# A change to a kernel

A Trainium2 kernel in raw Bass. Each change is traced through the code before it is run; then its result is given, and at the end why.

## The inputs

From the reference program:

~~~python
D_MODEL = 1024
BATCH = 1
SEQ = 256
DEPTH = 2
P_DIM = 256
D_FF = 2816
ML_HEADS = 4
ML_QK_DIM = 64
ML_V_DIM = 128
ML_CHUNK = 64
SW_Q_HEADS = 8
SW_KV_HEADS = 2
SW_HEAD_DIM = 64
WINDOW = 128
REL_BUCKETS = 32
REL_MAX_DIST = 128
EPS = 1e-6
ML_QK_W = ML_HEADS * ML_QK_DIM
ML_V_W = ML_HEADS * ML_V_DIM
SW_Q_W = SW_Q_HEADS * SW_HEAD_DIM
SW_KV_W = SW_KV_HEADS * SW_HEAD_DIM
SPLITS = (ML_QK_W, ML_QK_W, ML_V_W, ML_V_W, ML_HEADS, ML_HEADS, SW_Q_W, SW_KV_W, SW_KV_W, D_MODEL, D_MODEL)
D_IN = 2 * ML_QK_W + 2 * ML_V_W + 2 * ML_HEADS + SW_Q_W + 2 * SW_KV_W + 2 * D_MODEL
D_MIX = D_MODEL
D_CONV = D_MIX // 4
D_POOL = D_MIX // 4
D_ATTN = D_MIX // 2
N_HEADS = 4
HEAD_DIM = D_ATTN // (2 * N_HEADS)
V_DIM = 2 * HEAD_DIM
CONV_WIDTH = 31
POOL_WINDOWS = (2, 4, 8, 16)
N_POOL_GROUPS = len(POOL_WINDOWS)
POOL_GROUP_DIM = D_POOL // N_POOL_GROUPS
D_FF_2 = 256 * ((8 * D_MODEL // 3 + 255) // 256)
D_IN_2 = 2 * D_CONV + D_POOL + 3 * D_ATTN
Q_BLOCK = 128
def setup_inputs(seed=0):
    out = dict(first_inputs(seed))
    for name, value in second_inputs(seed + 1).items():
        if name != "x":
            out[name + "_2"] = value
    return out
def setup_inputs(seed=0):
    import zlib
    import numpy as np
    out = dict(_drawn_inputs(seed))
    spreads = {}
    factors = {'b_igate': 64.0,
     'q_norm': 5.946,
     'k_norm': 4.553,
     'sinks': 8.0,
     'ple_norm': 3.219,
     'ffn1_norm_2': 4.734,
     'mix_norm_2': 2.669,
     'conv_dw_bias_2': 4.148,
     'conv_ln_gain_2': 7.411,
     'conv_ln_bias_2': 7.102,
     'q_norm_2': 5.892,
     'k_norm_2': 5.709,
     'lambda_q1_2': 5.548,
     'lambda_k1_2': 3.854,
     'attn_subln_2': 5.222,
     'ffn2_norm_2': 6.426}
    for name, (base, spread) in spreads.items():
        noise = np.random.default_rng([zlib.crc32(name.encode()), seed]).standard_normal(out[name].shape)
        drawn = base * np.exp(spread * noise) if base else spread * noise
        out[name] = __import__('jax').numpy.asarray(drawn.astype(out[name].dtype))
    for name, factor in factors.items():
        out[name] = (out[name] * factor).astype(out[name].dtype)
    return out
~~~

## The kernel

This version passes the check below. Parts that the changes do not touch are left out, as marked.

~~~python
import math
from contextlib import ExitStack
import numpy as np
import concourse.bass as bass
from concourse import mybir
F32 = mybir.dt.float32
F32R = mybir.dt.float32r
BF16 = mybir.dt.bfloat16
ALU = mybir.AluOpType
ACT = mybir.ActivationFunctionType
AXX = mybir.AxisListType.X
P = 128
# ... lines 13 to 116 left out
def program(nc, d, out):
    ctx = ExitStack()
    with ctx:
# ... lines 120 to 306 left out
        def tensor(pe, w):
# ... lines 308 to 475 left out
            def mixer1(s, i, n, m, u0):
# ... lines 477 to 513 left out
                def logits(t, i0, bs):
                    nk = P if t == 0 else 2 * P
                    per = 512 // nk
                    w.wait_ge(*at("kT", i))
                    for k in range(i0 // 2, (i0 + per - 1) // 2 + 1):
                        w.wait_ge(*at("sqT", i, k))
                    for par in range(2):
                        fill(bs[par])
                    for c in range(i0, i0 + per):
                        for par in range(2):
                            rows = slice(64 * par, 64 * par + 64)
                            g = (2 * c + par) // 4
                            ins = pe.matmul(pb[bs[par]][:, (c - i0) * nk:(c - i0 + 1) * nk],
                                            sqT[rows, c, t * P:(t + 1) * P], kT1[rows, g, 0:nk], start=True, stop=True)
                            if c == i0 + per - 1:
                                ins.then_inc(*up("win_p", i, t, i0, par))
                    for par in range(2):
                        empties[bs[par]] = ("logit", i, t, i0, par)
# ... lines 532 to 581 left out
                    empties[b] = ("rec_v", i, t, "h", h0)
                def turn_hA(t, b):
                    w.wait_ge(*at("hA", i, t))
                    transposed(b, [qk[:, t, c * P:(c + 1) * P] for c in range(4)], "hat", i, t)
                    empties[b] = ("hal", i, t)
                emptied = ["qk", "skv", "sq", "mv", "mo", "g00", "g01", "g10", "g11"]
                def job(k, t):
                    group, j = divmod(k, 4)
                    ncols = 264 if group == 1 else 512
                    b0 = 2 * (group % 2)
                    unit_job(u0 + k, t, 2, (t, b0 + t, 0, ncols), XTh, XTl, [(2 * j, 0), (2 * j + 1, ncols)],
                             x_ready(n), j == 0, j == 3)
                    empties[b0 + t] = (emptied[group], i, t)
                def a_ready(c, t):
                    w.wait_ge(*at("hal", i, t))
                def b_ready(c, t):
                    w.wait_ge(*at("hbl", i, t))
                def m_ready(c, t):
                    w.wait_ge(*at("ml", i, c))
                def turn_mixed(c):
                    b = MIXED[c]
                    fill(b)
                    for t in range(2):
                        w.wait_ge(*at("m", i, t, c // 4))
                        ins = pe.transpose(pb[b][:, t * P:(t + 1) * P], gab[:, 1, t, c * P:(c + 1) * P], ident[:, :])
                    ins.then_inc(*up("mt", i, c))
                    empties[b] = ("ml", i, c)
                def a_job(c, j):
                    unit_job(u0 + 36 + c, j, 4, WIDE[j], HTh, HTl, [(c, 0)], a_ready, c == 0, c == 3)
                    empties[WIDE[j][1]] = ("a", i, WIDE[j][0], j // 2)
                def b_job(k, t):
                    h, j = divmod(k, 2)
                    unit_job(u0 + 40 + k, t, 2, (t, 4 + OB[t][h], 0, 512), HTh, HTl, [(4 + 2 * j, 0), (5 + 2 * j, 512)],
                             b_ready, j == 0, j == 1)
                    empties[4 + OB[t][h]] = ("b", i, t, h)
                def out(c, j):
                    unit_job(u0 + 44 + c, j, 4, WIDE[j], XTh, XTl, [(c, 0)], m_ready, c == 0, False)
                job(0, 0)
                turn_x(n, 4)
                turn_x(n, 6)
                turn_x(n, 5)
                turn_x(n, 7)
                job(0, 1)
                job(1, 0)
                job(1, 1)
                job(2, 0)
                job(2, 1)
                job(3, 0)
                job(3, 1)
                job(4, 0)
                job(4, 1)
                job(5, 0)
                job(5, 1)
                job(6, 0)
                job(6, 1)
                job(7, 0)
                job(7, 1)
                job(8, 0)
                job(8, 1)
                job(9, 0)
                job(9, 1)
                job(10, 0)
                job(10, 1)
                job(11, 0)
                job(11, 1)
                job(12, 0)
                turn_gates(7)
                turn_qk(0, 4)
                turn_qk(1, 5)
                job(12, 1)
                job(13, 0)
                job(13, 1)
                job(14, 0)
                job(14, 1)
                job(15, 0)
                job(15, 1)
                turn_sq(0, 6)
                turn_sq(1, 5)
                turn_k(4)
                job(16, 0)
# ... lines 662 to 670 stand in the diff
                job(19, 0)
                job(19, 1)
                job(20, 0)
                job(20, 1)
                job(21, 0)
                scores(0, (7, 4))
                scores(2, (5, 6))
                job(21, 1)
                job(22, 0)
                job(22, 1)
                job(23, 0)
                recall(1, 0, 5)
                recall(0, 2, 4)
                recall(0, 0, 7)
                recall(1, 2, 6)
                job(23, 1)
                job(24, 0)
                job(24, 1)
                job(25, 0)
                job(25, 1)
                job(26, 0)
                job(26, 1)
                job(27, 0)
                job(27, 1)
                turn_pr(0, 0, 7)
                turn_pr(0, 1, 4)
                job(28, 0)
                job(28, 1)
                job(29, 0)
                job(29, 1)
                job(30, 0)
                job(30, 1)
                turn_pr(1, 0, 5)
                turn_pr(1, 1, 6)
                job(31, 0)
                job(31, 1)
                job(32, 0)
                job(32, 1)
                job(33, 0)
                turn_pr(1, 3, 5)
                turn_pr(1, 2, 4)
                job(33, 1)
                values(0, 6)
                turn_hA(1, 4)
                values(1, 5)
                turn_hA(0, 7)
                job(34, 0)
                job(34, 1)
                job(35, 0)
                job(35, 1)
                a_job(0, 0)
                a_job(0, 1)
                a_job(0, 2)
                a_job(0, 3)
                a_job(1, 0)
                a_job(1, 1)
                a_job(1, 2)
                a_job(1, 3)
                a_job(2, 0)
                a_job(2, 1)
                a_job(2, 2)
                a_job(2, 3)
                a_job(3, 0)
                a_job(3, 1)
                a_job(3, 2)
                a_job(3, 3)
                b_job(0, 0)
                b_job(0, 1)
                b_job(1, 0)
                b_job(1, 1)
                b_job(2, 0)
                b_job(2, 1)
                turn_mixed(0)
                turn_mixed(1)
                turn_mixed(2)
                turn_mixed(3)
                b_job(3, 0)
                b_job(3, 1)
                out(0, 0)
                out(0, 1)
# ... lines 751 to 804 left out
            def mixer2(s, i, n, m, u0):
# ... lines 806 to 827 left out
                def logits(t, h0, bs):
                    w.wait_ge(*at("qT", i, h0 // 2))
                    w.wait_ge(*at("kT2", i, h0 // 2))
                    for c in range(2):
                        fill(bs[c])
                    for h in (h0, h0 + 1):
                        for c in range(2):
                            rows = slice(64 * c, 64 * c + 64)
                            ins = pe.matmul(pb[bs[c]][:, (h - h0) * S:(h - h0 + 1) * S],
                                            qT2[rows, h, t * P:(t + 1) * P], kT2[rows, h, :], start=True, stop=True)
                            if h > h0:
                                ins.then_inc(*up("map_p", i, t, h0, c))
                    for c in range(2):
                        empties[bs[c]] = [("map_v", i, t, h, c) for h in (h0, h0 + 1)]
# ... lines 842 to 860 left out
                    w.wait_ge(*at("yn", i, t))
                    transposed(b, [y[:, t, 512 + c * P:512 + (c + 1) * P] for c in range(4)], "yt", i, t)
                    empties[b] = ("yl", i, t)
                def pooled(j, b):
                    for t in range(2):
                        w.wait_ge(*at("upl", i, t))
                    w.wait_ge(*at("Pg"))
                    fill(b)
                    for g in (2 * j, 2 * j + 1):
                        for c in range(2):
                            for part in (uph, upl):
                                ins = pe.matmul(pb[b][0:64, (g % 2) * S:(g % 2 + 1) * S], part[:, c, g * 64:(g + 1) * 64],
                                                Pg[:, g, c, :], start=c == 0 and part is uph,
                                                stop=c == 1 and part is upl)
                    ins.then_inc(*up("pool_p", i, j))
                    empties[b] = ("dT", i, j)
                def pool_groups(b):
                    for j in range(2):
                        w.wait_ge(*at("dT", i, j))
                    w.wait_ge(*at("wg", i))
                    fill(b)
                    for g in range(4):
                        ins = pe.matmul(pb[b][64 * (g % 2):64 * (g % 2) + 64, (g // 2) * S:(g // 2 + 1) * S],
                                        wg[0:64, g, :], dT[:, g // 2, g % 2, :], start=True, stop=True)
                    ins.then_inc(*up("pool_p", i, "y"))
                    empties[b] = [("pool_l", i, c) for c in range(2)]
                groups = [(0, 4, 512, 2, 0, "z"), (4, 4, 512, 2, 2, "qn"), (8, 4, 512, 2, 0, "kn"),
                          (12, 2, 256, 4, 2, "upl"), (14, 4, 512, 2, 0, "v")]
                def job(k, t):
                    for k0, count, ncols, per, b0, emptied in groups:
                        if k0 <= k < k0 + count:
                            j = k - k0
                            unit_job(u0 + k, t, 2, (t, b0 + t, 0, ncols), XTh, XTl,
                                     [(per * j + c, c * ncols) for c in range(per)], x_ready(n), j == 0, j == count - 1)
                            empties[b0 + t] = (emptied, i, t)
                def y_ready(c, t):
                    if c < 2:
                        w.wait_ge(*at("conv_l", i))
                    elif c < 4:
                        w.wait_ge(*at("pool_l", i, c - 2))
                    else:
                        w.wait_ge(*at("yl", i, t))
                def out(k, j):
                    unit_job(u0 + k, j, 4, WIDE[j], HTh, HTl, [(OUT2[k - 18], 0)], y_ready, k == 18, False)
                job(0, 0)
                turn_x(n, 6)
                turn_x(n, 4)
                turn_x(n, 5)
                turn_x(n, 7)
                job(0, 1)
                job(1, 0)
                job(1, 1)
                job(2, 0)
                job(2, 1)
                job(3, 0)
                job(3, 1)
                job(4, 0)
                job(4, 1)
                turn_z(4)
                job(5, 0)
                job(5, 1)
                job(6, 0)
                job(6, 1)
                job(7, 0)
                job(7, 1)
                job(8, 0)
                job(8, 1)
                job(9, 0)
                job(9, 1)
                job(10, 0)
                job(10, 1)
                job(11, 0)
                job(11, 1)
                job(12, 0)
                turn_head("q", q2, 0, 5)
                job(12, 1)
                turn_head("q", q2, 1, 6)
                job(13, 0)
                job(13, 1)
                job(14, 0)
# ... lines 941 to 949 stand in the diff
                job(14, 1)
                job(15, 0)
                job(15, 1)
                job(16, 0)
                job(16, 1)
                job(17, 0)
                job(17, 1)
                out(18, 0)
                out(18, 1)
                turn_maps(0, 2, 6)
                turn_maps(0, 0, 5)
                turn_conv(4)
                out(18, 2)
                values(0, 7)
                turn_maps(1, 2, 6)
                turn_maps(1, 0, 5)
                turn_normed(4)
                out(18, 3)
                out(19, 0)
                out(19, 1)
                values(1, 5)
                out(19, 2)
                out(19, 3)
                out(20, 0)
                out(20, 1)
                out(20, 2)
                turn_y(0, 6)
                out(20, 3)
                out(21, 0)
                out(21, 1)
                turn_y(1, 7)
                out(21, 2)
                out(21, 3)
                out(22, 0)
                out(22, 1)
                out(22, 2)
                out(22, 3)
                out(23, 0)
                out(23, 1)
                out(23, 2)
                out(23, 3)
                tail(u0 + 24, HTh, HTl, [6, 7], y_ready, m)
            def warm_up(k):
                zero = sbuf_s[:, 0, 0, 0:P]
                for _ in range(WARM_UP[k]):
                    pe.matmul(pb[7][:, 0:P], zero, zero, start=True, stop=True)
            w.wait_ge(*at("cold"))
            warm_up(0)
            w.wait_ge(*at("ident"))
            for c in range(2):
                turn_x(0, c)
            warm_up(1)
            for s, (kind, layer, n, m, u0) in enumerate(stages):
                if kind == "ffn":
                    ffn(s, n, m, u0)
                elif kind == "mixer1":
                    mixer1(s, layer, n, m, u0)
                elif kind == "gate":
                    gate(s, layer, n, m, u0)
                else:
                    mixer2(s, layer, n, m, u0)
        def scalar(act, w):
            in_junk = []
            def copy(o, i, scale=1.0):
                return act.activation(o, i, ACT.Copy, scale=scale)
            def split(u):
                if u >= n_units:
                    return
                w.wait_ge(*at(f"raw{u % RAW_SLOTS}", u))
                if followed[u] is not None:
                    w.wait_ge(*at("used", followed[u]))
                c = cols[u]
                copy(high_w(u)[:, 0:c], raw[u % RAW_SLOTS][:, 0:c]).then_inc(*up("hi", u))
            def split_half(u, half):
                w.wait_ge(*at(f"half_in{2 * u + half}"))
                cut = slice(half * 512, half * 512 + 512)
                copy(whi[u][:, cut], raw[u][:, cut]).then_inc(*(up("hi", u) if half else up("hi", u, "a")))
            def step(s, k):
                for u in split_at(s, k):
                    split(u)
# ... lines 1030 to 1113 left out
            def mixer1(s, i, n, m, u0):
# ... lines 1115 to 1125 left out
                def mv_out(t):
                    evict(15, t, "mv", vx[:, t, :, 0:128], headed(pb[2 + t][:, :], 4))
# ... lines 1128 to 1161 left out
                def q_squares(t):
                    w.wait_ge(*at("r", n))
                    w.wait_ge(*ended(u0 + 11, t))
                    act.activation(tmp[:, t, :], pb[t][:, :], ACT.Square, scale=r_of(n)[:, t:t + 1]).then_inc(
                        *up("q_sq", i, t))
                def turned_sq(h, b):
                    w.wait_ge(*at("hcol"))
                    w.wait_ge(*at("sqt_p", i, h))
                    copy(sqT[:, 2 * h:2 * h + 2, :].rearrange("p c t -> p (c t)"), pb[b][:, :], gq).then_inc(
                        *up("sqT", i, h))
                def em_exp():
                    w.wait_ge(*at("gate_v", i, "em"))
                    act.activation(em, em, ACT.Exp).then_inc(*up("em", i))
                def decay_exp(h):
                    w.wait_ge(*at("gate_v", i, "decay", h, 0))
                    w.wait_ge(*at("gate_v", i, "decay", h, 1))
                    act.activation(E[:, h, :], E[:, h, :], ACT.Exp, scale=-1.0).then_inc(*up("E", i, h))
                def sink_exp(t):
                    es = col(i, f"es{t}", 8)
                    w.wait_ge(*at("win_v", i, t, "es"))
                    act.activation(es, es, ACT.Exp).then_inc(*up("es", i, t))
                def exp(t, h):
                    nm, den = col(i, f"nm{t}", 8), col(i, f"den{t}", 8)
                    w.wait_ge(*at("win_v", i, t, "nm"))
                    act.activation(pr_of[t][:, h, :], pr_of[t][:, h, :], ACT.Exp, bias=nm[:, h:h + 1],
                                   accum_out=den[:, h:h + 1]).then_inc(*up("pexp", i, t, h))
                def pr_copy(t, k, b):
                    w.wait_ge(*at("pt_p", i, t, k))
                    copy(flatT[t][:, k * 512:(k + 1) * 512], pb[b][:, :]).then_inc(*up("pt_a", i, t, k))
                def hA_squares(t):
                    w.wait_ge(*at("rec_v", i, t, "h", 0))
                    w.wait_ge(*at("rec_v", i, t, "h", 2))
                    w.wait_ge(*at("q_v", i, "ss"))
                    act.activation(tmp[:, t, :], qk[:, t, :], ACT.Square).then_inc(*up("hA_sq", i, t))
                def high_a(t, b):
                    w.wait_ge(*at("hat", i, t))
                    copy(HTh[:, 0:4, t * P:(t + 1) * P], four(pb[b][:, :])).then_inc(*up("hah", i, t))
                def high_b(t, b):
                    w.wait_ge(*at("hbt", i, t))
                    copy(HTh[:, 4:8, t * P:(t + 1) * P], four(pb[b][:, :])).then_inc(*up("hbh", i, t))
                def high_m(c):
                    w.wait_ge(*at("mt", i, c))
                    copy(XTh[:, c, :], pb[MIXED[c]][:, 0:S]).then_inc(*up("mh", i, c))
                square_x(n, 0)
                high_x(n, 4)
                high_x(n, 5)
                high_x(n, 6)
                high_x(n, 7)
                split(u0 + 1 + AHEAD)
                split(u0 + 0 + AHEAD)
                square_x(n, 1)
                split(u0 + 2 + AHEAD)
                split(u0 + 4 + AHEAD)
                split(u0 + 3 + AHEAD)
                qk_out(0)
                split(u0 + 5 + AHEAD)
                split(u0 + 6 + AHEAD)
                qk_out(1)
                split(u0 + 7 + AHEAD)
                skv_out(0)
                split(u0 + 9 + AHEAD)
                gate_abs()
                gate_exp()
                split(u0 + 8 + AHEAD)
                skv_out(1)
                key_squares()
                gate_ln()
                split(u0 + 10 + AHEAD)
                split(u0 + 11 + AHEAD)
                split(u0 + 12 + AHEAD)
                q_squares(1)
                q_squares(0)
                split(u0 + 13 + AHEAD)
                turned_qk(1, 5)
                split(u0 + 14 + AHEAD)
                split(u0 + 15 + AHEAD)
                turned_qk(0, 4)
                split(u0 + 16 + AHEAD)
                split(u0 + 17 + AHEAD)
                turned_sq(0, 6)
# ... lines 1242 to 1252 stand in the diff
                split(u0 + 20 + AHEAD)
                decay_exp(2)
                decay_exp(0)
                mo_out(0)
                exp(0, 0)
                split(u0 + 23 + AHEAD)
                split(u0 + 22 + AHEAD)
                decay_exp(3)
                split(u0 + 24 + AHEAD)
                exp(0, 4)
                mo_out(1)
                sink_exp(0)
                exp(0, 2)
                exp(0, 7)
                gate_out(0, 0)
                mo_gate()
                exp(0, 5)
                split(u0 + 25 + AHEAD)
                exp(1, 5)
                exp(1, 4)
                exp(0, 1)
                sink_exp(1)
                exp(1, 0)
                exp(1, 3)
                split(u0 + 26 + AHEAD)
                exp(1, 2)
                exp(1, 1)
                hA_squares(1)
                split(u0 + 28 + AHEAD)
                exp(1, 6)
                exp(1, 7)
                gate_out(0, 1)
                pr_copy(0, 1, 4)
                hA_squares(0)
                split(u0 + 27 + AHEAD)
                gate_out(1, 0)
                split(u0 + 30 + AHEAD)
                split(u0 + 29 + AHEAD)
                gate_out(1, 1)
                split(u0 + 34 + AHEAD)
                split(u0 + 31 + AHEAD)
                pr_copy(1, 3, 5)
                pr_copy(1, 1, 6)
                split(u0 + 33 + AHEAD)
                gate_out(2, 0)
                split(u0 + 32 + AHEAD)
                high_a(0, 7)
                high_a(1, 4)
                split(u0 + 35 + AHEAD)
                high_b(0, 6)
                gate_out(3, 0)
                gate_out(2, 1)
                gate_out(3, 1)
                split(u0 + 36 + AHEAD)
                split(u0 + 38 + AHEAD)
                split(u0 + 37 + AHEAD)
                high_b(1, 5)
                split(u0 + 40 + AHEAD)
                split(u0 + 39 + AHEAD)
                split(u0 + 41 + AHEAD)
                split(u0 + 42 + AHEAD)
                split(u0 + 43 + AHEAD)
                high_m(0)
                high_m(3)
                high_m(1)
                high_m(2)
                split(u0 + 44 + AHEAD)
                split(u0 + 45 + AHEAD)
                split(u0 + 46 + AHEAD)
                high_m(4)
                high_m(7)
                split(u0 + 47 + AHEAD)
                high_m(5)
                split(u0 + 48 + AHEAD)
                high_m(6)
                split(u0 + 49 + AHEAD)
                split(u0 + 50 + AHEAD)
                split(u0 + 51 + AHEAD)
                first_four(m)
            def gate(s, i, n, m, u0):
# ... lines 1333 to 1576 left out
        def vector(dve, w):
# ... lines 1578 to 1765 left out
            def mixer1(s, i, n, m, u0):
# ... lines 1767 to 1838 left out
                def logits(t, i0, par, b):
                    nk, j0 = (P, P) if t == 0 else (2 * P, 0)
                    per = 512 // nk
                    h0 = 4 * par + i0
                    w.wait_ge(*at("bias", 7))
                    w.wait_ge(*at("win_p", i, t, i0, par))
                    dve.tensor_tensor(pr_of[t][:, h0:h0 + per, :], pb[b][:, :].rearrange("p (h j) -> p h j", h=per),
                                      bias[:, h0:h0 + per, j0:256], ALU.add).then_inc(*up("logit", i, t, i0, par))
# ... lines 1847 to 1923 left out
                def hA_out(t):
                    w.wait_ge(*at("hA_v", i, t, "n"))
                    w.wait_ge(*at("mo_g", i, t))
                    dve.tensor_tensor(qk[:, t, :], qk[:, t, :], mo[:, t, :], ALU.mult).then_inc(*up("hA", i, t))
                def pr_scale(t, k):
                    n = 4 if t == 0 else 2
                    ps = pr_of[t][:, n * k:n * k + n, :]
                    rec = col(i, f"wrec{t}", 8)[:, n * k:n * k + n]
                    w.wait_ge(*at("win_v", i, t, "rec"))
                    dve.tensor_tensor(ps, ps, rec.unsqueeze(2).to_broadcast([P, n, ps.shape[2]]), ALU.mult).then_inc(
                        *up("prn", i, t, k))
                def low_mix(name, high, t, b, c0):
                    w.wait_ge(*at(high, i, t))
                    dve.tensor_tensor(HTl[:, c0:c0 + 4, t * P:(t + 1) * P], four(pb[b][:, :]),
                                      HTh[:, c0:c0 + 4, t * P:(t + 1) * P].bitcast(F32), ALU.subtract).then_inc(
                        *up(name, i, t))
                def low_a(t, b):
                    low_mix("hal", "hah", t, b, 0)
                def low_b(t, b):
                    low_mix("hbl", "hbh", t, b, 4)
                def gated_a(j):
                    t, b, c0, _ = WIDE[j]
                    gs = gab[:, 0, t, c0:c0 + 512]
                    w.wait_ge(*at(("g00", "g01")[j // 2], i, t))
                    w.wait_ge(*ended(u0 + 39, j))
                    dve.tensor_tensor(gs, gs, pb[b][:, :], ALU.mult).then_inc(*up("a", i, t, j // 2))
                def gated_b(t, h):
                    gs = gab[:, 1, t, h * 512:(h + 1) * 512]
                    w.wait_ge(*at(("g10", "g11")[h], i, t))
                    w.wait_ge(*ended(u0 + 41 + 2 * h, t))
                    dve.tensor_tensor(gs, gs, pb[4 + OB[t][h]][:, :], ALU.mult).then_inc(*up("b", i, t, h))
                def mix(t, h):
                    gs = gab[:, 1, t, h * 512:(h + 1) * 512]
                    w.wait_ge(*at("a", i, t, h))
                    w.wait_ge(*at("b", i, t, h))
                    dve.tensor_tensor(gs, gs, gab[:, 0, t, h * 512:(h + 1) * 512], ALU.add).then_inc(*up("m", i, t, h))
                def low_m(c):
                    w.wait_ge(*at("mh", i, c))
                    dve.tensor_tensor(XTl[:, c, :], pb[MIXED[c]][:, 0:S], XTh[:, c, :].bitcast(F32),
                                      ALU.subtract).then_inc(*up("ml", i, c))
                low_x(n, 7)
                low_x(n, 4)
                low_x(n, 5)
                split(u0 + 0 + AHEAD)
                mean_x(n)
                split(u0 + 2 + AHEAD)
                low_x(n, 6)
                split(u0 + 1 + AHEAD)
                split(u0 + 4 + AHEAD)
                split(u0 + 3 + AHEAD)
                split(u0 + 5 + AHEAD)
                gate_z(1)
                gate_z(0)
                split(u0 + 6 + AHEAD)
                gate_neg()
                split(u0 + 7 + AHEAD)
                gate_one()
                split(u0 + 9 + AHEAD)
                split(u0 + 8 + AHEAD)
                key_sum()
                key_mean()
                key_out(1, 0)
                split(u0 + 10 + AHEAD)
                key_out(1, 1)
                gate_log()
                split(u0 + 12 + AHEAD)
                q_sum()
                q_mean()
                gate_sum(7)
                split(u0 + 11 + AHEAD)
                split(u0 + 14 + AHEAD)
                split(u0 + 13 + AHEAD)
                q_out(0)
                key_out(0, 0)
                q_out(1)
                key_out(0, 1)
                gate_add(7)
                split(u0 + 15 + AHEAD)
                gate_max()
                split(u0 + 16 + AHEAD)
# ... lines 2004 to 2016 stand in the diff
                decay(3, 1)
                gate_em()
                decay(1, 1)
                decay(1, 0)
                decay(2, 0)
                split(u0 + 18 + AHEAD)
                split(u0 + 19 + AHEAD)
                decay(0, 1)
                logits(1, 0, 0, 7)
                logits(1, 2, 1, 6)
                split(u0 + 20 + AHEAD)
                weigh(1, 4)
                weigh(0, 7)
                weigh(2, 5)
                split(u0 + 21 + AHEAD)
                weigh(3, 6)
                window_top(1)
                window_max(1)
                recall_den(0, 2, 4)
                recall_den(0, 0, 7)
                split(u0 + 22 + AHEAD)
                window_neg(1)
                recall_den(1, 0, 5)
                split(u0 + 23 + AHEAD)
                recall_den(1, 2, 6)
                recall_abs(1)
                recall_max(1)
                recall_abs(0)
                recall_inv(1)
                recall_max(0)
                recall_out(1, 2, 6)
                recall_inv(0)
                window_sink(1)
                mo_gain(1)
                recall_out(0, 2, 4)
                recall_out(1, 0, 5)
                split(u0 + 24 + AHEAD)
                window_sum(0)
                window_inv(0)
                pr_scale(0, 0)
                pr_scale(0, 1)
                recall_out(0, 0, 7)
                split(u0 + 25 + AHEAD)
                split(u0 + 26 + AHEAD)
                pr_copy(0, 0, 7)
                hA_sum(0)
                split(u0 + 27 + AHEAD)
                hA_sum(1)
                window_sum(1)
                window_inv(1)
                split(u0 + 28 + AHEAD)
                pr_scale(1, 0)
                pr_scale(1, 1)
                hA_mean(0)
                split(u0 + 29 + AHEAD)
                hA_mean(1)
                pr_scale(1, 2)
                pr_scale(1, 3)
                split(u0 + 30 + AHEAD)
                hA_norm(1)
                mo_gain(0)
                pr_copy(1, 0, 5)
                hA_out(1)
                pr_copy(1, 2, 4)
                hA_norm(0)
                split(u0 + 31 + AHEAD)
                hA_out(0)
                split(u0 + 32 + AHEAD)
                split(u0 + 33 + AHEAD)
                split(u0 + 34 + AHEAD)
                low_a(0, 7)
                low_a(1, 4)
                low_b(0, 6)
                split(u0 + 36 + AHEAD)
                split(u0 + 35 + AHEAD)
                low_b(1, 5)
                split(u0 + 38 + AHEAD)
                split(u0 + 37 + AHEAD)
                gated_a(0)
                split(u0 + 40 + AHEAD)
# ... lines 2097 to 2148 left out
            def mixer2(s, i, n, m, u0):
# ... lines 2150 to 2186 left out
                def biased(t, h, c, b):
                    j = 4 * c + h
                    w.wait_ge(*at("slope"))
                    w.wait_ge(*at("map_p", i, t, h - h % 2, c))
                    dve.tensor_tensor_reduce(pr2[:, t, j, :], pb[b][:, (h % 2) * S:(h % 2 + 1) * S], slope[:, h, t, :],
                                             -1.0, -NEG, ALU.add, ALU.min, col(i, f"nm{t}", 8)[:, j:j + 1]).then_inc(
                        *up("map_v", i, t, h, c))
# ... lines 2194 to 2233 left out
                def pool_mean(j, b):
                    w.wait_ge(*at("pool_p", i, j))
                    w.wait_ge(*at("rn", i))
                    dve.tensor_tensor(dT[:, j, :, :].rearrange("p g t -> p (g t)"), pb[b][0:64, :], rn[:, j, :],
                                      ALU.mult).then_inc(*up("dT", i, j))
                def pool_low(c, b):
                    for k in range(2):
                        w.wait_ge(*at("pool_h", i, k))
                    axpy(HTl[:, 2 + c, :], pb[b][:, c * S:(c + 1) * S], (gp0, gp1)[c], HTh[:, 2 + c, :].bitcast(F32),
                         ALU.mult, ALU.subtract).then_inc(*up("pool_l", i, c))
                def conv_stats(t, b):
                    w.wait_ge(*at("pair", i, "acc"))
                    dve.bn_stats(stats[:, 6 * t:6 * t + 6], pb[b][:, t * S:(t + 1) * S]).then_inc(
                        *up("conv_v", i, "stats", t))
                def conv_mean(t):
                    w.wait_ge(*at("conv_v", i, "stats", t))
                    dve.bn_aggr(mean_var[:, 2 * t:2 * t + 2], stats[:, 6 * t:6 * t + 6]).then_inc(
                        *up("conv_v", i, "mv", t))
                def conv_var():
                    w.wait_ge(*at("conv_v", i, "mv", 0))
                    w.wait_ge(*at("conv_v", i, "mv", 1))
                    dve.tensor_scalar(col(i, "v_conv", 2), mean_var.rearrange("p (t j) -> p t j", j=2)[:, :, 1], 1.0,
                                      EPS, ALU.mult, ALU.add).then_inc(*up("conv_v", i, "v"))
                def conv_norm(t, b):
                    w.wait_ge(*at("conv_r", i))
                    dve.tensor_scalar(z[:, t, :], pb[b][:, t * S:(t + 1) * S], mean_var[:, 2 * t:2 * t + 1],
                                      col(i, "r_conv", 2)[:, t:t + 1], ALU.subtract, ALU.mult).then_inc(
                        *up("zn", i, t))
                def conv_low():
                    w.wait_ge(*at("conv_h", i))
                    dve.tensor_tensor(HTl[:, 0:2, :], yc, HTh[:, 0:2, :].bitcast(F32), ALU.subtract).then_inc(
                        *up("conv_l", i))
                low_x(n, 4)
                split(u0 + 6)
                low_x(n, 5)
                low_x(n, 6)
                split(u0 + 7)
                mean_x(n)
                low_x(n, 7)
                split(u0 + 8)
                split(u0 + 9)
                z_out(1)
                z_out(0)
                split(u0 + 10)
                tap(0)
                tap(1)
                tap(2)
                tap(3)
                tap(4)
                tap(5)
                tap(6)
                tap(7)
                split(u0 + 11)
                tap(8)
                tap(9)
                tap(10)
                tap(11)
                split(u0 + 12)
                head_sum("q")
                head_mean("q")
                tap(12)
                tap(13)
                tap(14)
                tap(15)
                split(u0 + 13)
                head_out("q", q2, 0, 2)
                head_out("q", q2, 1, 3)
                tap(16)
                head_sum("k")
                head_mean("k")
                lam_out()
                tap(17)
                split(u0 + 14)
                tap(18)
                tap(19)
                tap(20)
                tap(21)
                head_out("k", k2, 0, 0)
                head_out("k", k2, 1, 1)
                up_low(0)
                up_low(1)
# ... lines 2315 to 2329 stand in the diff
                split(u0 + 15)
                tap(25)
                biased(1, 2, 1, 2)
                biased(1, 3, 1, 2)
                biased(1, 2, 0, 5)
                biased(1, 1, 0, 3)
                biased(1, 0, 1, 6)
                biased(1, 1, 1, 6)
                biased(1, 0, 0, 3)
                weights_inv(0)
                biased(1, 3, 0, 5)
                weights_lam(0)
                split(u0 + 18)
                pool_low(1, 7)
                tap(26)
                difference(0, 1)
                tap(27)
                difference(0, 3)
                tap(28)
                tap(29)
                difference(0, 2)
                difference(0, 0)
                weights_inv(1)
                tap(30)
                pool_low(0, 7)
                weights_lam(1)
                conv_stats(0, 4)
                conv_stats(1, 4)
                conv_mean(0)
                conv_mean(1)
                difference(1, 0)
                conv_var()
                difference(1, 1)
                difference(1, 3)
                difference(1, 2)
                conv_norm(0, 4)
                conv_norm(1, 4)
                split(u0 + 19)
                y_sum(0)
                split(u0 + 20)
                y_mean(0)
                split(u0 + 22)
                conv_low()
                y_sum(1)
                y_mean(1)
                y_out(0, 7)
                split(u0 + 21)
                y_out(1, 5)
                low_y(0, 6)
                split(u0 + 23)
                low_y(1, 7)
                split(u0 + 24)
                split(u0 + 26)
                split(u0 + 25)
                split(u0 + 27)
                split(u0 + 28)
                into_x(u0 + 25, [1.0, 1.0], m)
            low_x(0, 0)
            low_x(0, 1)
            split_half(0, 0)
            low_x(0, 2)
            low_x(0, 3)
            split_half(0, 1)
            split_half(1, 0)
            split_half(1, 1)
            split(2)
            for c in range(4, 8):
                low_x(0, c)
            split(3)
            for s, (kind, layer, n, m, u0) in enumerate(stages):
                if kind == "ffn":
                    if n == 8:
                        w.wait_ge(*at("postc"))
                        w.wait_ge(*at("gcol"))
                        dve.tensor_tensor(pcol[:, :], gcol[:, 11 * KD:12 * KD], postc[:, :], ALU.mult).then_inc(
                            *up("pcol"))
                    ffn(s, layer, n, m, u0)
                elif kind == "mixer1":
                    mixer1(s, layer, n, m, u0)
                elif kind == "gate":
# ... lines 2410 to 2748 left out
~~~

## The check

Each version is built for the chip and then run in the instruction-level simulator with its race detector on. The run must end, and the outputs must be finite and agree with the reference within bounds. A version can fail by a data race, a semaphore race, a deadlock, NaN or inf, wrong values, a read of memory that it has not written, or a refusal by the build. The simulator fills memory that was never written with NaN and refuses most reads of bytes that still belong to an earlier tile.

## Change 1, to the kernel above

~~~diff
--- before.py
+++ after.py
@@ -662,9 +662,9 @@
                 job(16, 1)
                 logits(0, 0, (5, 6))
                 turn_rows(4)
+                logits(1, 0, (7, 2))
+                logits(1, 2, (3, 6))
                 job(17, 0)
-                logits(1, 0, (7, 4))
-                logits(1, 2, (5, 6))
                 job(17, 1)
                 job(18, 0)
                 job(18, 1)
@@ -941,9 +941,9 @@
                 turn_head("k", k2, 0, 7)
                 turn_head("k", k2, 1, 5)
                 pooled(0, 2)
-                logits(0, 0, (6, 3))
-                logits(0, 2, (5, 7))
-                pooled(1, 2)
+                pooled(1, 3)
+                logits(0, 0, (6, 7))
+                logits(0, 2, (2, 5))
                 logits(1, 0, (3, 6))
                 pool_groups(7)
                 logits(1, 2, (5, 2))
@@ -1242,11 +1242,11 @@
                 turned_k(4)
                 turned_sq(1, 5)
                 mv_out(0)
+                mv_out(1)
                 split(u0 + 19 + AHEAD)
                 split(u0 + 18 + AHEAD)
                 exp(0, 3)
                 exp(0, 6)
-                mv_out(1)
                 decay_exp(1)
                 em_exp()
                 split(u0 + 21 + AHEAD)
@@ -2004,13 +2004,13 @@
                 logits(0, 0, 1, 6)
                 gate_columns(4)
                 logits(0, 0, 0, 5)
-                logits(1, 0, 1, 4)
+                logits(1, 0, 1, 2)
                 window_top(0)
                 window_max(0)
                 decay(0, 0)
                 decay(2, 1)
                 window_sink(0)
-                logits(1, 2, 0, 5)
+                logits(1, 2, 0, 3)
                 split(u0 + 17 + AHEAD)
                 window_neg(0)
                 decay(3, 0)
@@ -2315,15 +2315,15 @@
                 split(u0 + 16)
                 tap(22)
                 pool_mean(0, 2)
+                pool_mean(1, 3)
                 biased(0, 0, 0, 6)
                 biased(0, 1, 0, 6)
-                biased(0, 0, 1, 3)
-                biased(0, 1, 1, 3)
-                biased(0, 2, 1, 7)
-                biased(0, 3, 1, 7)
-                pool_mean(1, 2)
-                biased(0, 2, 0, 5)
-                biased(0, 3, 0, 5)
+                biased(0, 0, 1, 7)
+                biased(0, 1, 1, 7)
+                biased(0, 2, 1, 5)
+                biased(0, 3, 1, 5)
+                biased(0, 2, 0, 2)
+                biased(0, 3, 0, 2)
                 tap(23)
                 split(u0 + 17)
                 tap(24)
~~~

### Trace

1. The hunks, in order.
 - Tensor, mixer1: `logits(1, 0, …)` and `logits(1, 2, …)` move from after `job(17, 0)` to before it. Banks (7, 4) and (5, 6) become (7, 2) and (3, 6).
 - Tensor, mixer2: `pooled(1, 2)` becomes `pooled(1, 3)`, placed straight after `pooled(0, 2)`. `logits(0, 0, …)` goes from (6, 3) to (6, 7), and `logits(0, 2, …)` from (5, 7) to (2, 5).
 - Scalar, mixer1: `mv_out(1)` moves up, directly behind `mv_out(0)`.
 - Vector, mixer1: `logits(1, 0, 1, 4)` reads bank 2 instead of 4, and `logits(1, 2, 0, 5)` reads bank 3 instead of 5.
 - Vector, mixer2: `pool_mean(1, 2)` becomes `pool_mean(1, 3)` and moves up. The `biased(0, …)` banks change to 6, 7, 5, 2.

2. Mixer1, who owns banks 2 and 3. In `job`, `group, j = divmod(k, 4)` and `b0 = 2 * (group % 2)`.
 - k = 12..15 is group 3, so b0 = 2, with `emptied[3]` = "mv".
 - k = 16..19 is group 4, so b0 = 0, with "mo".
 - k = 20..23 is group 5, so b0 = 2 again.
 - The new logits stand after `job(16, 1)`. Banks 2 and 3 then hold finished group 3 sums, and jobs 16 to 19 write only banks 0 and 1. No accumulation group is open in either bank.

3. Is the group 3 data read before it is overwritten? `job(15, t)` leaves `empties[2 + t] = ("mv", i, t)`. `logits` calls `fill(bs[par])` before its first matmul. The body of `fill` is left out, but its role with `empties` is plain from every caller. The reader is `mv_out(t)`, which is `evict(15, t, "mv", …, pb[2 + t])`. So the write to bank 2 waits for mv 0 and the write to bank 3 for mv 1. The Trainium skill states that two engines in one PSUM bank and quadrant at once raise an error; this wait keeps ScalarE and TensorE apart.

4. Do the bank numbers match on both sides?
 - `logits(1, 0, (7, 2))`: par 0 goes to 7, par 1 to 2. Vector reads `logits(1, 0, 0, 7)` and `logits(1, 0, 1, 2)`.
 - `logits(1, 2, (3, 6))`: par 0 goes to 3, par 1 to 6. Vector reads `logits(1, 2, 0, 3)` and `logits(1, 2, 1, 6)`.
 - For t = 1, nk = 256 and per = 2, so 512 fp32 columns fill exactly one bank. All four agree.

5. Can the earlier wait on "mv" close a cycle? PE now waits for mv 1 before `job(17, 0)`.
 - Had `mv_out(1)` stayed behind `exp(0, 3)`, Scalar would wait on "nm" from `window_neg(0)`. Vector reaches that only after `logits(1, 2, 0, 3)`, which needs PE's write to bank 3, which needs mv 1. That would be a cycle.
 - The third hunk puts `mv_out(1)` before `exp(0, 3)`. Ahead of it stand `turned_sq(1, 5)` and `mv_out(0)`.
 - PE's own `logits(0, 0, (5, 6))` already waits for `sqT` k = 0 and 1 (per = 4). Scalar therefore must pass `split(u0 + 17 + AHEAD)` without needing anything later on PE than `job(16, 1)`, in the old kernel as well.
 - `mv_out(1)` itself belongs to unit 15, already issued on PE. The cycle is absent.

6. The other fills of these calls.
 - Bank 7 was last filled by `turn_gates(7)`. Its readers `gate_sum(7)` and `gate_add(7)` precede the logits on Vector.
 - Bank 6 carries `("logit", i, 0, 0, 1)`, raised by `logits(0, 0, 1, 6)`, whose input is PE's earlier `logits(0, 0, (5, 6))`.
 - `gate_columns(4)` comes after that read and depends on `turn_rows(4)`, which precedes the new calls on PE.
 - Nothing here points forward on PE.

7. What follows in banks 2 to 6?
 - `job(20, 0)` refills bank 2 and now waits for `("logit", i, 1, 0, 1)`; `job(20, 1)` refills bank 3 and waits for `("logit", i, 1, 2, 0)`.
 - Vector reaches those after window_top/max, two decays and `window_sink(0)`; in the printed order `split(u0 + 17 + AHEAD)` comes after `logits(1, 2, 0, 3)`. The bodies of the decays are left out, but by their names they work on gate data gathered by `gate_columns`, ahead of `job(17, 0)`.
 - `scores(0, (7, 4))` finds bank 4 last used by `turn_rows(4)`, the same entry the old `logits(1, 0, (7, 4))` waited on. The decays took no data from bank 4 after that call in the old order either, since logits overwrote it.
 - `scores(2, (5, 6))` finds `("logit", i, 0, 0, 0)` on 5 and `("logit", i, 1, 2, 1)` on 6, both real increments.

8. Does the early win_p expose `pr_of[1]`? Vector writes it in the same queue place as before. The completion of `job(17, 0)` drops out of what win_p implies, and that job reads XTh/XTl and weights, not the logits buffers shown. The allocation lines are left out, so no overlay is assumed.

9. Mixer2, the pooled pair. `groups` gives k = 12, 13 banks 2 and 3, `("upl", i, t)`. `pooled` waits upl for both t, then fills 2 (upl 0) and 3 (upl 1). `pool_mean(0, 2)` and `pool_mean(1, 3)` read 2 and 3 and raise dT 0 and dT 1. Vector runs both before any `biased`, and PE issues both before any `logits`, so neither waits on the other's later work.

10. Mixer2, the logits banks, walked.
 - `logits(0, 0, (6, 7))`: 6 was last used by `turn_head("q", q2, 1, 6)`, 7 by `turn_head("k", k2, 0, 7)`. The call also waits `kT2` 0, that transpose's result.
 - `logits(0, 2, (2, 5))`: fill(2) waits dT 0; 5 comes from the other k turn, and `kT2` 1 is waited.
 - `logits(1, 0, (3, 6))`: fill(3) waits dT 1; fill(6) waits map_v (0, 0, 0) and (0, 1, 0).
 - `pool_groups(7)`: fill(7) waits map_v for c = 1, h = 0, 1.
 - `logits(1, 2, (5, 2))`: fill(5) waits c = 1, h = 2, 3; fill(2) waits c = 0, h = 2, 3.

11. Vector side: `biased(0, 0/1, 0, 6)`, `(0, 0/1, 1, 7)`, `(0, 2/3, 1, 5)`, `(0, 2/3, 0, 2)` match step 10 entry by entry. The t = 1 calls use 2 for c = 1, h = 2, 3; 5 for c = 0, h = 2, 3; 3 for c = 0, h = 0, 1; 6 for c = 1, h = 0, 1. They match `(3, 6)` and `(5, 2)`. Each PE fill that waits on a Vector line has that line standing before every Vector line needing that fill's output.

12. Row tiles: c (or par) selects rows 0–63 or 64–127 and also the bank. The Trainium skill warns of different row tiles in one bank at the same time; each call keeps its two in separate banks. Reuse by the other row half, such as bank 2 going from c = 0 to c = 1, lies behind the map_v waits.

13. Weighing. The riskiest new access is the mixer1 logits write into banks 2 and 3 while mv may still be unread. It is closed by `empties[b0 + t] = (emptied[group], i, t)` with `fill`, and its deadlock side by the moved `mv_out(1)`. Bank numbers agree everywhere printed. What remains is the unseen bodies of `fill`, `turn_rows` and the decays. The forecast is that the version passes.

Verdict before the run: it passes the check (chance of passing: 88 in 100).

### Result

The version passed the check. It also gave the right result on a Trainium2 chip.

## Why change 1 passed

A near version deadlocked:

~~~text
DeadlockException: Deadlock detected!
simulate(): machine quiescent with 27 timeline(s) still parked — deadlock:
  core 0 I-13432: parked on SemWait { wait: SyncWait { sync_type: semaphore, id: 112, ant_name: Some("s_small_product"), wait_mode: sem_ge_imm, wait_value: Some(8), wait_reg: None }, receive_overhead_ns: 7 }
  core 0 I-1581: parked on SemWait { wait: SyncWait { sync_type: semaphore, id: 116, ant_name: Some("s_evicted"), wait_mode: sem_ge_imm, wait_value: Some(6), wait_reg: None }, receive_overhead_ns: 12 }
[cut]
~~~

From that version to this one:

~~~diff
--- before.py
+++ after.py
@@ -1243,9 +1243,9 @@
                 turned_sq(1, 5)
                 mv_out(0)
+                mv_out(1)
                 split(u0 + 19 + AHEAD)
                 split(u0 + 18 + AHEAD)
                 exp(0, 3)
                 exp(0, 6)
-                mv_out(1)
                 decay_exp(1)
                 em_exp()
~~~

The easiest break is the wait that the moved logits add. `job` leaves `empties[b0 + t] = (emptied[group], i, t)`, so `logits(1, 2, (3, 6))` cannot fill bank 3 until `mv_out(1)` has emptied it. In the near version Scalar issues `exp(0, 3)` and `exp(0, 6)` before `mv_out(1)`. `exp` waits for "nm" of t = 0, and Vector makes it in `window_neg(0)`, after `logits(1, 2, 0, 3)`. That line waits for the product which PE may not write. PE, Vector and Scalar thus form a cycle.

The message fits. Scalar's printed evictions are `qk_out` 0 and 1, `skv_out` 0 and 1, then `mv_out` 0 and 1, so the sixth is `mv_out(1)`; `s_evicted` >= 6 is likely PE at bank 3. The `s_small_product` wait at 8 is likely Vector at `logits(1, 2, 0, 3)`, which waits for "win_p" from PE's matmul; `exp` waits for "win_v", which Vector raises. The lines that map signals to semaphores are not printed. The message names no engines, and its list is cut.

The moved line `mv_out(1)`, now straight after `mv_out(0)`, breaks the cycle: it precedes every `exp`. The deciding rule comes from the code: an instruction behind an unmet wait on its own queue cannot supply what that wait depends on. Matching banks on both sides, such as (7, 2) and (3, 6), keep the values right.

The trace in hindsight. The forecast was right. Step 5 decided it: it traced a cycle that the near version has, and closed it with the moved `mv_out(1)`.

Step 7 is false in "Vector reaches those after window_top/max, two decays and `window_sink(0)`". Only `logits(1, 2, 0, 3)` stands there; `logits(1, 0, 1, 2)` precedes `window_top(0)`. The waits of `job(20, 0)` and `job(20, 1)` still point backward.

The role of `fill` in step 3 and the decays in step 7 rested on left-out bodies, and step 8 on left-out allocations. The pass settles those doubts for the simulator, and the chip run gave the right result. The near version's message agrees with `fill` waiting on the eviction.

To carry over. When a matmul is moved earlier into a bank that another engine must first empty, check that the emptying instruction stands, on its own queue, before any wait that depends on that matmul's result.
